# A change to a kernel

A Trainium2 kernel in Tile for eight cores. Each change is traced through the code before it is run; then its result is given, and at the end why.

## The inputs

From the reference program:

~~~python
D_MODEL = 1024
BATCH = 1
SEQ = 2048
DEPTH = 1
GRID_W = 64
CTX_LEN = 256
N_HEADS = 8
HEAD_DIM = 64
D_ATTN = N_HEADS * HEAD_DIM
D_HYENA = 512
HYENA_ORDER = 2
FILTER_HIDDEN = 64
POS_BANDS = 16
POS_FEATS = 1 + 2 * POS_BANDS
DECAY_TARGET = 1e-2
DECAY_FAST_PCT = 0.3
DECAY_SLOW_PCT = 1.5
D_FF = 2816
CONV_WIDTH = 3
WIN_ROWS = 8
WIN_COLS = 16
ROPE_BASE = 10000.0
RMS_EPS = 1e-6
N_BRANCHES = 2
N_MOD = 6
D_IN = 3 * D_ATTN + (HYENA_ORDER + 1) * D_HYENA + N_BRANCHES * D_MODEL
kernel_name = 'hybrid_na_hyena_convffn_dit_block'
~~~

The reference program's inputs, by name, type and shape, before any split over the cores:

~~~text
x: bfloat16 [1, 2048, 1024]
c: bfloat16 [1, 1024]
ctx: bfloat16 [1, 256, 1024]
c_ctx: bfloat16 [1024]
w_mod: bfloat16 [1, 1024, 6144]
b_mod: bfloat16 [1, 6144]
norm_mix_pre: bfloat16 [1, 1024]
norm_mix_post: bfloat16 [1, 1024]
norm_ffn_pre: bfloat16 [1, 1024]
norm_ffn_post: bfloat16 [1, 1024]
w_in: bfloat16 [1, 1024, 5120]
b_in: bfloat16 [1, 5120]
na_rpb: bfloat16 [1, 8, 15, 31]
hy_conv_w: bfloat16 [1, 3, 1536]
hy_conv_b: bfloat16 [1, 1536]
hy_filt_w1: bfloat16 [1, 33, 64]
hy_filt_b1: bfloat16 [1, 64]
hy_filt_w2: bfloat16 [1, 64, 64]
hy_filt_b2: bfloat16 [1, 64]
hy_filt_w3: bfloat16 [1, 64, 1024]
hy_filt_b3: bfloat16 [1, 1024]
hy_sin_freq: bfloat16 [1, 2, 64]
hy_decay: bfloat16 [1, 2, 512]
hy_skip: bfloat16 [1, 512]
w_o_na: bfloat16 [1, 512, 1024]
w_o_hy: bfloat16 [1, 512, 1024]
w_out: bfloat16 [1, 1024, 1024]
ffn_w_up: bfloat16 [1, 1024, 5632]
ffn_conv_w: bfloat16 [1, 3, 5632]
ffn_conv_b: bfloat16 [1, 5632]
ffn_w_down: bfloat16 [1, 2816, 1024]
~~~

## The kernel

This version passes the check below.

~~~python
import math
import ml_dtypes
import numpy as np
import concourse.bass as bass
from concourse import mybir
BF = mybir.dt.bfloat16
F32 = mybir.dt.float32
AF = mybir.ActivationFunctionType
ALU = mybir.AluOpType
AX = mybir.AxisListType
NPBF = ml_dtypes.bfloat16
RG = [list(range(8))]
AXES = ("core_a", "core_b", "hbm")
NEG = -1.0e30
T = 256
W = 290
D = 1024
KD = 8
EPS = 1e-6
DBG = None
def input_shard_spec():
    return {
        "ctx": (None, AXES, None),
        "na_rpb": (None, AXES, None, None),
    }
_CONST_LAYOUT = {}
def _consts():
    two_pi = 2.0 * math.pi
    parts = {}
    parts["ident"] = np.eye(128)
    parts["ones"] = np.ones((128, 128))
    sq, pq, sk, pk = (np.zeros((128, 128)) for _ in range(4))
    for i in range(64):
        sq[i, i] = 1.0
        sk[64 + i, i] = 1.0
        if i % 32 < 16:
            pq[i + 16, i] = -1.0
            pk[64 + i + 16, i] = -1.0
        else:
            pq[i - 16, i] = 1.0
            pk[64 + i - 16, i] = 1.0
    for m in (sq, pq, sk, pk):
        m[:, 64:] = m[:, :64]
    parts["sq"], parts["pq"], parts["sk"], parts["pk"] = sq, pq, sk, pk
    k1 = np.arange(17)
    def stage1(n1s):
        ang = two_pi * np.outer(n1s, k1) / 32.0
        return np.stack([np.sin(ang), np.cos(ang), -np.sin(ang)], axis=1)
    f = stage1(np.arange(16))
    s1z = np.zeros((8, 16, 3, 17, 8))
    for c in range(8):
        s1z[c, :, :, :, c] = f
    parts["s1z"] = s1z.reshape(128, 408)
    f = stage1(np.arange(32)).reshape(2, 16, 3, 17)
    s1k = np.zeros((2, 4, 16, 3, 17, 4))
    for c in range(4):
        s1k[:, c, :, :, :, c] = f
    parts["s1k"] = s1k.reshape(128, 204)
    n1 = np.arange(16)
    e4 = np.zeros((32, 4, 4, 16))
    for j in range(32):
        if j <= 16:
            v = np.cos(two_pi * n1 * j / 32.0) * (1.0 if j in (0, 16) else 2.0)
        else:
            v = -2.0 * np.sin(two_pi * n1 * (j - 16) / 32.0)
        for c in range(4):
            e4[j, c, c, :] = v / 4096.0
    parts["e4"] = e4.reshape(128, 64)
    flip = np.zeros((128, 128))
    for p in range(64):
        flip[p, 63 - p] = 1.0
        flip[p, 64 + 63 - p] = 1.0
    parts["flip"] = flip
    qc = np.arange(64)[:, None]
    kc = np.arange(64)[None, :]
    cs = np.clip(qc - 8, 0, 48)
    m = np.where((kc >= cs) & (kc < cs + 16), 0.0, NEG)
    parts["colmask"] = np.concatenate([m, m], axis=0)
    off = 0
    _CONST_LAYOUT.clear()
    for name, a in parts.items():
        _CONST_LAYOUT[name] = (off, off + a.shape[1])
        off += a.shape[1]
    cb = np.concatenate(list(parts.values()), axis=1).astype(NPBF)
    n2 = np.arange(128)
    k2 = np.arange(128)
    th = two_pi * ((n2[:, None, None] * (k1[None, :, None] + 32 * k2[None, None, :])) % 4096) / 4096.0
    fwd = np.stack([np.cos(th), -np.sin(th)], axis=2).astype(NPBF)
    tht = np.transpose(th, (2, 1, 0))
    inv = np.stack([np.cos(tht), np.sin(tht)], axis=2).astype(NPBF)
    pos = np.arange(2048)
    row = (pos // 64).astype(np.float64)
    col = (pos % 64).astype(np.float64)
    invf = 10000.0 ** (-np.arange(16) / 16.0)
    ang = np.zeros((64, 2048))
    for i in range(64):
        ang[i] = (row if i < 32 else col) * invf[i % 16]
    rope = np.stack([np.cos(ang), np.sin(ang)], axis=1)
    rope = np.concatenate([rope, rope], axis=0).astype(NPBF)
    def feats(p):
        p = p.astype(np.float32)
        t = p / np.float32(2047)
        bands = np.linspace(1e-4, 15, 16).astype(np.float32)
        a = np.float32(2.0 * math.pi / 2048) * p[:, None] * bands[None, :]
        a = a.astype(np.float64)
        return np.concatenate([t[:, None], np.cos(a), -np.sin(a)], axis=1).T
    zf = np.concatenate(
        [feats(pos), feats((2048 - pos) % 2048), np.ones((1, 2048))], axis=0
    ).astype(np.float32)
    edge = np.ones((8, 2), np.float32)
    edge[0, 0] = 0.0
    edge[7, 1] = 0.0
    colf = np.zeros((128, 4), np.float32)
    colf[:, 0] = 1.0
    colf[:64, 0] = 0.125
    colf[:, 1] = np.where(np.arange(128) < 64, -1.0 / 2047, 1.0 / 2047)
    colf[:, 2] = np.where(np.arange(128) < 64, 0.0, -2048.0 / 2047)
    colf[:, 3] = EPS
    pair = np.zeros((128, 128), np.float32)
    for i in range(128):
        pair[i, i % 64] = 1.0
        pair[i, 64 + i % 64] = 1.0
    return dict(cb=cb, fwd=fwd, inv=inv, rope=rope, zf=zf, edge=edge, colf=colf, pair=pair)
def kernel(tc, ins, outs):
    nc = tc.nc
    C = _consts()
    dram = {k: nc.inline_tensor(v, name="cst_" + k) for k, v in C.items()}
    L = dict(_CONST_LAYOUT)
    out = outs[0]
    cst = tc.alloc_tile_pool(name="cst", bufs=1)
    w8p = tc.alloc_tile_pool(name="w8", bufs=4)
    act = tc.alloc_tile_pool(name="act", bufs=1)
    ps = tc.alloc_tile_pool(name="ps", bufs=1, space=bass.MemoryType.PSUM)
    drp = tc.alloc_tile_pool(name="drp", bufs=1, space=bass.MemoryType.DRAM)
    def mm_ps(name, dtype=F32, shape=None):
        return ps.tile(shape or [128, 512], dtype, name=name, tag="mm", bufs=4)
    def big_ps(name):
        return ps.tile([128, 1024], F32, name=name, tag="big", bufs=2)
    def dbg(name, t):
        if DBG is not None:
            DBG(tc, name, t)
    V, S, G, PE = nc.vector, nc.scalar, nc.gpsimd, nc.tensor
    order_ = tc.manual_schedule(engines={
        mybir.EngineType.SP, mybir.EngineType.Pool, mybir.EngineType.PE, mybir.EngineType.DVE, mybir.EngineType.Activation,
    })
    order_.__enter__()
    mall = act.tile([128, 8, 4], F32, name="mall")
    mallB = act.tile([128, 8, 4], F32, name="mallB")
    rAt, rBt, rCt = (act.tile([128, 8, T], BF, name="r" + n, tag="r" + n) for n in "ABC")
    rA, rB, rC = rAt[:], rBt[0:64], rCt[:]
    rV = act.tile([128, 8, 2, 64], BF, name="rV")
    rX = act.tile([64, 8, 32], BF, name="rX")
    rU = drp.tile([32, 8, 64], BF, name="rU")
    YR = act.tile([128, 8, 258], BF, name="YR")
    mid = tc.collective(
        replica_groups=RG, sems=9,
        shared_outs=[mall[:], mallB[:], rA, rB, rC, rV[:], rX[:], rU[:], YR[:]],
    )
    cc = mid.__enter__()
    semi = iter(cc.sems)
    def exchange(dst, src, **pattern):
        sem = next(semi)
        inc = cc.remote_dma_broadcast_einops(dst, src, remote_sem=sem, **pattern)
        cc.wait_inc(sem, inc, acquire=[dst])
    def a2a(dst, src):
        exchange(dst, src, rearrange="R p S f -> S p R f")
    RA_ = cst.tile([16, 128], BF, name="RA_")
    RB_ = cst.tile([120, 128], BF, name="RB_")
    def K(name, p0=0, p1=128):
        a, b = L[name]
        return cbt[p0:p1, a:b]
    ncb = C["cb"].shape[1]
    cbt = cst.tile([128, ncb], BF, name="cbt")
    rows = lambda src: src.rearrange("(a b) -> a b", b=128)
    x = ins["x"]
    xt = act.tile([128, 2, D], BF, name="xt", tag="a1")
    xh = act.tile([34, D], BF, name="xh", tag="xh")
    nc.scalar.dma_start(out=RA_[0:8], in_=rows(ins["c"][0, :]))
    nc.scalar.dma_start(out=RA_[8:16], in_=rows(ins["c_ctx"][:]))
    nc.scalar.dma_start(out=cbt[:, 0:256], in_=dram["cb"][:, 0:256])
    nc.scalar.dma_start(out=xh[1:33, :], in_=ins["ctx"][0])
    colf = cst.tile([128, 4], F32, name="colf")
    nc.scalar.dma_start(out=colf[:], in_=dram["colf"][:])
    pid = nc.sync.partition_id()
    nc.sync.dma_start(out=xt[:], in_=x[0, bass.ds(pid * T, T), :].rearrange("(a p) d -> p a d", p=128))
    wmv = ins["w_mod"][0].rearrange("(k p) n -> p k n", p=128)
    wma = act.tile([128, 8, 256], BF, name="wma", tag="FA")
    nc.sync.dma_start(out=xh[0:1, :], in_=x[0, bass.ds((pid * T + T) % 2048, 1), :])
    nc.sync.dma_start(out=xh[33:34, :], in_=x[0, bass.ds((pid * T + 2047) % 2048, 1), :])
    nc.sync.dma_start(out=wma[:], in_=wmv[:, :, bass.ds(pid * 256, 256)])
    zft = act.tile([67, 2048], F32, name="zft", tag="f8a")
    zf = zft[:]
    nc.sync.dma_start(out=zf, in_=dram["zf"][:])
    nc.sync.dma_start(out=RB_[72:120], in_=rows(ins["b_mod"][0, :]))
    for i, nm in enumerate(("norm_mix_pre", "norm_mix_post", "norm_ffn_pre", "norm_ffn_post")):
        nc.sync.dma_start(out=RB_[40 + 8 * i : 48 + 8 * i], in_=rows(ins[nm][0, :]))
    nc.sync.dma_start(out=RB_[0:40], in_=rows(ins["b_in"][0]))
    ident = K("ident")
    ones = K("ones")
    epsc = colf[:, 3:4]
    w1s = cst.tile([67, 128], BF, name="w1s")
    w2s = cst.tile([128, 128], BF, name="w2s")
    w3s = cst.tile([128, 128], BF, name="w3s")
    sfb = cst.tile([128, 2, 2, 64], BF, name="sfb")
    RC_ = cst.tile([16, 128], BF, name="RC_")
    RD_ = cst.tile([8, 128], BF, name="RD_")
    rp = cst.tile([15, 128], BF, name="rp")
    for t in (w1s, w2s, w3s, RC_, RD_, rp):
        V.memset(t[:], 0.0)
    two = lambda row: row.rearrange("o (e d) -> o e d", e=1)
    halves = lambda row: row.rearrange("o (e d) -> o e d", e=2)
    for l in range(2):
        nc.gpsimd.dma_start(out=sfb[:, l], in_=two(ins["hy_sin_freq"][0, l : l + 1, :]).broadcast_to([128, 2, 64]))
    for d in range(2):
        c0 = 64 * d
        nc.gpsimd.dma_start(out=w1s[33 * d : 33 * d + 33, c0 : c0 + 64], in_=ins["hy_filt_w1"][0])
    nc.gpsimd.dma_start(out=halves(w1s[66:67, :]), in_=two(ins["hy_filt_b1"][0:1, :]).broadcast_to([1, 2, 64]))
    nc.gpsimd.dma_start(out=rp[:, 48:79], in_=ins["na_rpb"][0, 0])
    iot = act.tile([128, 512], F32, name="iot", tag="zr")
    G.iota(iot[:], pattern=[[1, 512]], base=0, channel_multiplier=0, allow_small_or_imprecise_dtypes=True)
    gp = nc.gpsimd.partition_id()
    for d in range(2):
        c0 = 64 * d
        nc.gpsimd.dma_start(out=w2s[c0 : c0 + 64, c0 : c0 + 64], in_=ins["hy_filt_w2"][0])
        nc.gpsimd.dma_start(out=w3s[c0 : c0 + 64, c0 : c0 + 64], in_=ins["hy_filt_w3"][0, :, bass.ds(gp * 64 + 512 * d, 64)])
    nc.gpsimd.dma_start(out=halves(RC_[11:12, :]), in_=two(ins["hy_filt_b2"][0:1, :]).broadcast_to([1, 2, 64]))
    nc.gpsimd.dma_start(out=halves(RC_[12:13, :]), in_=two(ins["hy_sin_freq"][0, 1:2, :]).broadcast_to([1, 2, 64]))
    nc.gpsimd.dma_start(out=halves(RC_[8:9, :]), in_=halves(ins["hy_filt_b3"][0:1, :])[:, :, bass.ds(gp * 64, 64)])
    nc.gpsimd.dma_start(out=halves(RC_[9:10, :]), in_=ins["hy_decay"][0:1, :, bass.ds(gp * 64, 64)])
    nc.gpsimd.dma_start(out=RC_[10:11, 0:64], in_=ins["hy_skip"][0:1, bass.ds(gp * 64, 64)])
    S.preload_act_table_set("natural_log_exp_and_others")
    colA = cst.tile([128, 16], F32, name="colA")
    pt = mm_ps("pt", BF, [128, 1024])
    PE.transpose(pt[:, 0:16], RA_[:], ident[0:16, 0:16])
    V.tensor_copy(colA[:], pt[:, 0:16])
    sg = act.tile([128, 16], F32, name="sg")
    S.activation(sg[:], colA[:], AF.Exp, scale=-1.0)
    V.tensor_scalar(sg[:], sg[:], 1.0, None, ALU.add)
    V.reciprocal(sg[:], sg[:])
    ct = act.tile([128, 2, 8], BF, name="ct")
    V.tensor_tensor(ct[:].rearrange("p a b -> p (a b)"), sg[:], colA[:], ALU.mult)
    xT = act.tile([128, 8, W + 1], BF, name="xT")
    sqx = act.tile([128, 8, W], BF, name="sqx", tag="sq")
    pss = big_ps("pss")
    for k in range(8):
        p = mm_ps("px", BF, [128, 1024])
        for a in range(2):
            PE.transpose(p[:, 128 * a : 128 + 128 * a], xt[:, a, k * 128 : k * 128 + 128], ident)
        PE.transpose(p[:, 256:290], xh[:, k * 128 : k * 128 + 128], ident[0:34, 0:34])
        V.tensor_copy(xT[:, k, 1:291], p[:, 0:290])
        S.activation(sqx[:, k, :], xT[:, k, 1:291], AF.Square)
    pm = mm_ps("pm")
    for i in range(2):
        for k in range(8):
            PE.matmul(pm[:, 2 * i : 2 * i + 2], wma[:, k, i * 128 : i * 128 + 128], ct[:, :, k], start=(k == 0), stop=(k == 7))
    msend = act.tile([128, 4], F32, name="msend")
    V.tensor_copy(msend[:], pm[:, 0:4])
    exchange(mall[:], msend[:], repeat="R p f -> S p R f")
    for k in range(8):
        PE.matmul(pss[:, 0:W], ones, sqx[:, k, :], start=(k == 0), stop=(k == 7))
    w1f = act.tile([67, 128], F32, name="w1f")
    V.scalar_tensor_tensor(w1f[:], w1s[:], 1.0 / (2 * math.pi), sfb[0:67, 0].rearrange("p a b -> p (a b)"), ALU.mult, ALU.mult)
    V.tensor_copy(xT[:, :, 0], xT[:, :, 290])
    rst = act.tile([128, W], F32, name="rst")
    rsb = act.tile([128, W + 1], BF, name="rsb")
    S.activation(rst[:], pss[:, 0:W], AF.Ln, scale=1.0 / D, bias=epsc)
    S.activation(rsb[:, 1:291], rst[:], AF.Exp, scale=-0.5)
    V.tensor_copy(rsb[:, 0:1], rsb[:, 290:291])
    modA = act.tile([128, 16, 2], F32, name="modA")
    modB = act.tile([128, 32], F32, name="modB")
    rpd = drp.tile([15, 128], BF, name="rpd")
    nc.gpsimd.dma_start(out=rpd[:], in_=rp[:])
    cw, cbv = ins["hy_conv_w"], ins["hy_conv_b"]
    for r, lo, c0 in ((0, 1024, 0), (0, 0, 64), (4, 512, 0)):
        nc.gpsimd.dma_start(out=RD_[r : r + 3, c0 : c0 + 64], in_=cw[0, :, bass.ds(gp * 64 + lo, 64)])
        nc.gpsimd.dma_start(out=RD_[r + 3 : r + 4, c0 : c0 + 64], in_=cbv[0:1, bass.ds(gp * 64 + lo, 64)])
    toe = cst.tile([64, 15, 64], BF, name="toe")
    nc.gpsimd.dma_start(out=toe[:], in_=_rd(rpd, 0, [[1, 64], [128, 15], [1, 64]]))
    edge = cst.tile([128, 2], F32, name="edge")
    nc.gpsimd.dma_start(out=edge[:], in_=dram["edge"][bass.ds(gp, 1), :].broadcast_to([128, 2]))
    pair = cst.tile([128, 128], F32, name="pair")
    nc.sync.dma_start(out=pair[:], in_=dram["pair"][:])
    vbias = cst.tile([128, 512], BF, name="vbias")
    nc.sync.dma_start(out=vbias[:], in_=ins["b_in"][0:1, 1024:1536].broadcast_to([128, 512]))
    R2 = cst.tile([128, 128], BF, name="R2")
    R3 = cst.tile([48, 128], BF, name="R3")
    fcw = ins["ffn_conv_w"][0].rearrange("t (a b) -> (t a) b", b=128)
    nc.sync.dma_start(out=R2[:], in_=fcw[0:128])
    nc.sync.dma_start(out=R3[0:4], in_=fcw[128:132])
    nc.sync.dma_start(out=R3[4:48], in_=ins["ffn_conv_b"][0].rearrange("(a b) -> a b", b=128))
    gate = drp.tile([128, 4], F32, name="gate")
    nc.sync.dma_start(out=gate[:], in_=msend[:])
    wi = ins["w_in"][0].rearrange("(k p) n -> p k n", p=128)
    wp = {}
    def load_w(nm, o, parts=1, tag="w8"):
        t = w8p.tile([128, 8, 512], BF, name="w" + nm, tag=tag, bufs=2 if tag == "wx" else None)
        n = 512 // parts
        for h in range(parts):
            nc.sync.dma_start(out=t[:, :, n * h : n * h + n], in_=wi[:, :, 512 * o + n * h : 512 * o + n * h + n])
        wp[nm] = t
    load_w("vh", 5, 2)
    load_w("x0", 3, 2)
    load_w("x1", 4)
    nc.sync.dma_start(out=cbt[:, 256:ncb], in_=dram["cb"][:, 256:ncb])
    load_w("q", 0)
    load_w("k", 1, tag="wx")
    load_w("v", 2, tag="wx")
    ci = act.tile([128, 2, 17, 2, 128], BF, name="ci", tag="ci")
    fwd, inv = ci[:, 0], ci[:, 1]
    nc.sync.dma_start(out=fwd, in_=dram["fwd"][:])
    rope = act.tile([128, 2, 2048], BF, name="rope", tag="f8b")
    gates_n = [0]
    def after(ap):
        t = drp.tile(list(ap.shape), BF, name=f"after{gates_n[0]}")
        gates_n[0] += 1
        nc.sync.dma_start(out=t[:], in_=ap)
    h1t = act.tile([128, 2048], F32, name="h1t", tag="f8b")
    h1 = h1t[:]
    h2 = act.tile([128, 2048], BF, name="h2", tag="a9")
    MAGIC = 12582912.0
    SIN2PI = 6.2831
    b2c = act.tile([128, 3], F32, name="b2c")
    def mlp_post(layer, n, p):
        sl = slice(n * 512, n * 512 + 512)
        rn = act.tile([128, 512], F32, name="rn", tag="rr", bufs=2)
        if layer == 0:
            V.tensor_scalar(rn[:], p, MAGIC, None, ALU.add)
        else:
            V.tensor_scalar(rn[:], p, b2c[:, 0:1], MAGIC, ALU.add, ALU.add)
        V.scalar_tensor_tensor(rn[:], rn[:], MAGIC, p, ALU.subtract, ALU.subtract)
        bias = b2c[:, 1:2] if layer else 0.0
        S.activation((h1 if layer == 0 else h2)[:, sl], rn[:], AF.Sin, scale=-SIN2PI, bias=bias)
    cols = cst.tile([128, 120], F32, name="cols")
    pt = mm_ps("pt2", BF, [128, 1024])
    PE.transpose(pt[:, 0:120], RB_[:], ident[0:120, 0:120])
    V.tensor_copy(cols[:], pt[:, 0:120])
    hT = act.tile([128, 8, W], BF, name="hT", tag="hT")
    pl1 = []
    def l1p(n):
        return pl1[n // 2][:, 512 * (n % 2) : 512 * (n % 2) + 512]
    def l1_mm(n):
        if n % 2 == 0:
            pl1.append(big_ps("pf1"))
        PE.matmul(l1p(n), w1f[:], zf[:, n * 512 : n * 512 + 512], start=True, stop=True)
    for n in range(2):
        l1_mm(n)
    for k in range(8):
        V.tensor_tensor(hT[:, k, :], xT[:, k, 0:W], rsb[:, 0:W], ALU.mult)
    mall_v = mall[:].rearrange("p r (i j) -> p (r i) j", j=2)
    V.tensor_tensor(modA[:], mall_v, cols[:, 72:88].rearrange("p (i o) -> p i o", o=1).broadcast_to([128, 16, 2]), ALU.add)
    mc = act.tile([128, 7, 8], F32, name="mc")
    gpre = cols[:, 40:48]
    V.scalar_tensor_tensor(mc[:, 0], modA[:, 8:16, 0], 1.0, gpre, ALU.add, ALU.mult)
    V.scalar_tensor_tensor(mc[:, 1], modA[:, 8:16, 1], 1.0, gpre, ALU.add, ALU.mult)
    for k in range(8):
        V.tensor_scalar(hT[:, k, 0:258], hT[:, k, 0:258], mc[:, 0, k : k + 1], modA[:, k, 0:1], ALU.mult, ALU.add)
    for n in range(2):
        mlp_post(0, n, l1p(n))
    for k in range(8):
        S.activation(hT[:, k, 258:W], hT[:, k, 258:W], AF.Identity, scale=mc[:, 1, k : k + 1], bias=modA[:, k, 1:2])
    gbh = act.tile([128, 16], F32, name="gbh")
    V.tensor_scalar(gbh[:], cols[:, 24:40], 0.5, None, ALU.mult)
    qb = act.tile([128, 4], F32, name="qb")
    V.tensor_scalar(qb[:], cols[:, 0:4], 0.125, None, ALU.mult)
    dbg("hT", hT)
    sA = act.tile([128, 8, T], BF, name="sA", tag="sA")
    sB = act.tile([64, 8, T], BF, name="sB", tag="sB")
    sC = act.tile([128, 8, T], BF, name="sC", tag="sC")
    sV = act.tile([128, 8, 2, 64], BF, name="sV", tag="xh")
    sX = act.tile([64, 8, 32], BF, name="sX")
    sU = act.tile([32, 8, 64], BF, name="sU")
    def proj(nm, bc, buf, p0, c1, m):
        p = mm_ps("pj")
        for k in range(8):
            PE.matmul(p[:, 1:c1], wp[nm][:, k, m * 128 : m * 128 + 128], hT[:, k, 1:c1], start=(k == 0), stop=(k == 7))
        proj_post(nm, bc, buf, p0, m, p)
    def proj_post(nm, bc, buf, p0, m, p):
        for h in range(2):
            s = 2 * m + h
            pin = slice(64 * h, 64 * h + 64)
            bias = (qb if nm == "q" else cols)[pin, bc + m : bc + m + 1]
            sc = 0.125 if nm == "q" else 1.0
            pairs = [(buf[p0 : p0 + 64, s, :], p[pin, 1:257])]
            if nm == "k":
                pairs.append((sX[:, s, :], p[pin, 258:W]))
            for o_, i_ in pairs:
                if m % 2 == 0:
                    S.activation(o_, i_, AF.Identity, bias=bias, scale=sc)
                elif nm == "q":
                    V.tensor_scalar(o_, i_, sc, bias, ALU.mult, ALU.add)
                else:
                    V.tensor_scalar(o_, i_, bias, None, ALU.add)
    vps = [mm_ps("pj") for _ in range(4)]
    for k in range(8):
        for m in range(4):
            PE.matmul(vps[m][:, 1:257], wp["vh"][:, k, m * 128 : m * 128 + 128], hT[:, k, 1:257], start=(k == 0), stop=(k == 7))
    w2f = act.tile([128, 128], F32, name="w2f")
    for n in (2, 3):
        l1_mm(n)
    for m in range(4):
        proj_post("vh", 20, sC, 0, m, vps[m])
    for n in (2, 3):
        mlp_post(0, n, l1p(n))
    V.scalar_tensor_tensor(w2f[:], w2s[:], 1.0 / (2 * math.pi), sfb[:, 1].rearrange("p a b -> p (a b)"), ALU.mult, ALU.mult)
    colC = cst.tile([128, 16], F32, name="colC")
    pt = mm_ps("pt3", BF, [128, 1024])
    PE.transpose(pt[:, 0:16], RC_[:], ident[0:16, 0:16])
    V.tensor_copy(colC[:], pt[:, 0:16])
    V.scalar_tensor_tensor(b2c[:, 0:1], colC[:, 11:12], 1.0 / (2 * math.pi), colC[:, 12:13], ALU.mult, ALU.mult)
    V.tensor_scalar(b2c[:, 1:2], b2c[:, 0:1], SIN2PI, None, ALU.mult)
    def mlp(n):
        p = mm_ps("pf")
        PE.matmul(p[:], w2f[:], h1[:, n * 512 : n * 512 + 512], start=True, stop=True)
        mlp_post(1, n, p[:])
    for m in range(4):
        proj("x0", 12, sC, 64, 257, m)
        if m >= 2:
            mlp(m - 2)
    a2a(rC, sC[:])
    kk = act.tile([128, 2048], BF, name="kk", tag="cC")
    ksum = act.tile([128, 8], F32, name="ksum")
    def filt(n):
        sl = slice(n * 512, n * 512 + 512)
        ex = act.tile([128, 512], F32, name="ex", tag="rr", bufs=2)
        S.activation(ex[:], iot[:], AF.Exp, scale=dec[:, 1:2], bias=dec[:, 2 + n : 3 + n])
        p = mm_ps("pf3")
        PE.matmul(p[:], w3s[:], h2[:, sl], start=True, stop=True)
        V.scalar_tensor_tensor(kk[:, sl], p[:], colC[:, 8:9], ex[:], ALU.add, ALU.mult)
        if n == 0:
            V.memset(kk[64:128, 0:1], 0.0)
        ab = act.tile([128, 512], BF, name="ab", tag="t2", bufs=2)
        S.activation(ab[:], kk[:, sl], AF.Abs, accum_out=ksum[:, 2 + n : 3 + n])
    for m in range(4):
        proj("x1", 16, sB, 0, 257, m)
        if m == 0:
            after(sB[:, 0, 0:8])
            wmb = w8p.tile([128, 8, 512], BF, name="wmb", tag="w8")
            nc.sync.dma_start(out=wmb[:], in_=wmv[:, :, bass.ds(pid * 512 + 2048, 512)])
            nc.sync.dma_start(out=rope[:], in_=dram["rope"][:])
        if m < 2:
            mlp(m + 2)
    a2a(rB, sB[:])
    S.preload_act_table_set("exp_and_others")
    dec = act.tile([128, 8], F32, name="dec")
    S.activation(dec[:, 0:1], colC[:, 9:10], AF.Abs)
    V.tensor_tensor(dec[:, 1:2], dec[:, 0:1], colf[:, 1:2], ALU.mult)
    V.tensor_tensor(dec[:, 2:3], dec[:, 0:1], colf[:, 2:3], ALU.mult)
    for n in range(1, 4):
        V.scalar_tensor_tensor(dec[:, 2 + n : 3 + n], dec[:, 1:2], 512.0 * n, dec[:, 2:3], ALU.mult, ALU.add)
    for m in range(4):
        proj("q", 0, sA, 0, 257, m)
        if m == 0:
            after(sA[0:64, 0, 0:8])
            load_w("g0", 6)
            load_w("g1", 7)
        filt(m)
    kb = act.tile([128, 2048], BF, name="kb", tag="a3")
    kd = drp.tile([2, 64, 2048], BF, name="kd")
    kr = act.tile([128, 16, 128], BF, name="kr", tag="a4")
    bful = act.tile([128, 15, 64], BF, name="bful")
    bint = act.tile([128, 13, 64], BF, name="bint")
    bed = {i: act.tile([128, 12, 64], BF, name=f"bed{i}") for i in (0, 1, 14, 15)}
    def bias_full(a, b):
        p = mm_ps("pbz")
        n = (b - a) * 64
        PE.matmul(p[:, 0:n], K("flip", 0, 64), toe[:, a:b, :], start=True, stop=True)
        V.tensor_tensor(
            bful[:, a:b, :],
            p[:, 0:n].rearrange("p (j c) -> p j c", c=64),
            K("colmask").rearrange("p (o c) -> p o c", o=1).broadcast_to([128, b - a, 64]),
            ALU.add,
        )
    def bias_edge(i):
        for h in range(2):
            r = 2 * i + h
            o = 7 - r if i < 2 else 31 - r
            V.tensor_copy(bed[i][64 * h : 64 * h + 64, 0:8, :], bful[64 * h : 64 * h + 64, o : o + 8, :])
    for m in range(4):
        proj("k", 4, sA, 64, W, m)
        if m in (1, 2):
            bias_full(*((0, 8), (8, 15))[m - 1])
        elif m == 3:
            V.tensor_reduce(ksum[:, 0:1], ksum[:, 2:6], AX.X, ALU.add)
            pks = mm_ps("pks")
            PE.matmul(pks[:, 0:1], pair[:], ksum[:, 0:1], start=True, stop=True)
    a2a(rA, sA[:])
    a2a(rX[:], sX[:])
    V.reciprocal(ksum[:, 1:2], pks[:, 0:1])
    V.tensor_scalar(kb[:], kk[:], ksum[:, 1:2], None, ALU.mult)
    V.scalar_tensor_tensor(kb[0:64, 0:1], kk[0:64, 0:1], ksum[0:64, 1:2], colC[0:64, 10:11], ALU.mult, ALU.add)
    V.memset(bint[:, 0:9, :], NEG)
    V.memset(bint[:, 9:13, :], 0.0)
    V.tensor_copy(bint[0:64, 0:8, :], bful[0:64, 3:11, :])
    V.tensor_copy(bint[64:128, 1:9, :], bful[64:128, 3:11, :])
    for a, (c0, n) in enumerate(((258, 32), (1, 128), (129, 128))):
        p = mm_ps("pjv")
        for k in range(8):
            PE.matmul(p[0:n, :], hT[:, k, c0 : c0 + n], wp["v"][:, k, :], start=(k == 0), stop=(k == 7))
        dst_ = sV[:, :, a - 1, :] if a else sU[:]
        V.tensor_tensor(
            dst_, p[0:n, :].rearrange("p (s c) -> p s c", s=8),
            vbias[0:n, :].rearrange("p (s c) -> p s c", s=8), ALU.add,
        )
        if a == 0:
            a2a(rU[:], sU[:])
            after(sU[:, 0, 0:8])
            nc.sync.dma_start(out=inv, in_=dram["inv"][:])
    nc.gpsimd.dma_start(out=kd[:].rearrange("d c t -> (d c) t"), in_=kb[:])
    exchange(rV[:].rearrange("p r a c -> p r (a c)"), sV[:].rearrange("p r a c -> p r (a c)"), rearrange="R p S f -> S p R f")
    for d in range(2):
        nc.gpsimd.dma_start(out=kr[64 * d : 64 * d + 64], in_=_rd(kd, d * 64 * 2048, [[128, 64], [4 * 2048, 16], [1, 128]]))
    flat = {n: t.rearrange("p r t -> p (r t)") for n, t in (("A", rA), ("B", rB), ("C", rC))}
    vx = act.tile([128, 2, 64], BF, name="vx")
    for h in range(2):
        nc.sync.dma_start(out=vx[:, h, :], in_=_rd(rU, 256 * h, [[64, 4], [512, 32], [1, 64]]))
    load_w("g2", 8)
    load_w("g3", 9)
    w8v = lambda src: src.rearrange("(k p) n -> p k n", p=128)
    colD = cst.tile([128, 8], F32, name="colD")
    pt = mm_ps("pt5", BF, [128, 1024])
    PE.transpose(pt[:, 0:8], RD_[:], ident[0:8, 0:8])
    V.tensor_copy(colD[:], pt[:, 0:8])
    dg = act.tile([128, 6, 128], BF, name="dg")
    for j in range(6):
        c = j if j < 3 else 1 + j
        V.tensor_scalar(dg[:, j, :], ident, colD[:, c : c + 1], None, ALU.mult)
    cC = act.tile([128, 2048], BF, name="cCt", tag="cC")
    zz = act.tile([64, 2048], BF, name="zz", tag="sB")
    def conv(n):
        for nm, j0, pn in (("C", 0, 128), ("B", 3, 64)):
            p = mm_ps("pcv")
            u = flat[nm]
            t0 = n * 512
            PE.matmul(p[0:pn, :], dg[0:pn, j0 + 1, 0:pn], u[0:pn, t0 : t0 + 512], start=True, stop=False)
            a = 1 if n == 0 else 0
            PE.matmul(p[0:pn, a:512], dg[0:pn, j0, 0:pn], u[0:pn, t0 + a - 1 : t0 + 511], start=False, stop=False)
            b = 511 if n == 3 else 512
            PE.matmul(p[0:pn, 0:b], dg[0:pn, j0 + 2, 0:pn], u[0:pn, t0 + 1 : t0 + b + 1], start=False, stop=True)
            if nm == "C":
                S.activation(cC[:, t0 : t0 + 512], p[:], AF.Identity, bias=colD[:, 3:4])
            else:
                V.scalar_tensor_tensor(zz[:, t0 : t0 + 512], p[0:64, :], colD[0:64, 7:8], cC[0:64, t0 : t0 + 512], ALU.add, ALU.mult)
    for n in range(4):
        conv(n)
    zd = drp.tile([64, 2048], BF, name="zd")
    nc.gpsimd.dma_start(out=zd[:], in_=zz[:])
    zr = act.tile([128, 8, 128], BF, name="zr", tag="zr")
    nc.gpsimd.dma_start(out=zr[:], in_=_rd(zd, 0, [[128, 128], [8 * 2048, 8], [1, 128]]))
    dbg("zz", zz)
    def stage2(src, mats, k0, n, name):
        p = mm_ps(name)
        pv = p[:].rearrange("p (k s c) -> p k s c", k=4, s=2)
        for k in range(n):
            PE.matmul(pv[:, k], mats[:, k0 + k, 0, :], src[:, 1:3, k0 + k, :], start=True, stop=False)
            PE.matmul(pv[:, k], mats[:, k0 + k, 1, :], src[:, 0:2, k0 + k, :], start=False, stop=True)
        return pv
    HA = act.tile([128, 3, 17, 64], BF, name="HA", tag="FA")
    for g in range(0, 16, 2):
        p = mm_ps("pk1")
        for e in range(2):
            PE.matmul(p[:, 204 * e : 204 * e + 204], kr[:, g + e, :], K("s1k"), start=True, stop=True)
        dst_ = HA[:].rearrange("p a b c -> p (a b) c")[:, :, g * 4 : g * 4 + 8].rearrange("p m (e c) -> p e m c", e=2)
        src_ = p[:, 0:408].rearrange("p (e a c) -> p e a c", e=2, c=4)
        if g % 4 == 0:
            S.activation(dst_, src_, AF.Copy)
        else:
            V.tensor_copy(dst_, src_)
    Hs = act.tile([128, 17, 2, 64], BF, name="Hs")
    for k0 in range(0, 17, 4):
        n = min(4, 17 - k0)
        pv = stage2(HA, fwd, k0, n, "pk2")
        if k0 % 8 == 0:
            S.activation(Hs[:, k0 : k0 + n], pv[:, 0:n], AF.Copy)
        else:
            V.tensor_copy(Hs[:, k0 : k0 + n], pv[:, 0:n])
    dbg("Hs", Hs)
    pm = mm_ps("pmb")
    for i in range(4):
        for k in range(8):
            PE.matmul(pm[:, i : i + 1], wmb[:, k, i * 128 : i * 128 + 128], ct[:, 0:1, k], start=(k == 0), stop=(k == 7))
    msendB = act.tile([128, 4], F32, name="msendB")
    V.tensor_copy(msendB[:], pm[:, 0:4])
    exchange(mallB[:], msendB[:], repeat="R p f -> S p R f")
    qr = act.tile([128, 2048], BF, name="qr", tag="a1")
    kr_ = act.tile([128, 2048], BF, name="krt", tag="a3")
    kc = rX[:].rearrange("p r t -> p (r t)")
    def rotate(n):
        sl = slice(n * 512, n * 512 + 512)
        rt = act.tile([128, 2, 512], BF, name="rt", tag="rr", bufs=2)
        V.tensor_tensor(rt[:, 0, :], flat["A"][:, sl], rope[:, 0, sl], ALU.mult)
        V.tensor_tensor(rt[:, 1, :], flat["A"][:, sl], rope[:, 1, sl], ALU.mult)
        for sel, per, dst_ in (("sq", "pq", qr), ("sk", "pk", kr_)):
            p = mm_ps("prt")
            PE.matmul(p[:], K(sel), rt[:, 0, :], start=True, stop=False)
            PE.matmul(p[:], K(per), rt[:, 1, :], start=False, stop=True)
            S.activation(dst_[:, sl], p[:], AF.Copy)
    gt = act.tile([128, 16, 258], BF, name="gt", tag="f8a")
    def gates(j):
        p = mm_ps("pg")
        for k in range(8):
            PE.matmul(p[:, 0:258], wp[f"g{j // 4}"][:, k, (j % 4) * 128 : (j % 4) * 128 + 128], hT[:, k, 0:258], start=(k == 0), stop=(k == 7))
        S.activation(gt[:, j, :], p[:, 0:258], AF.Tanh, scale=0.5, bias=gbh[:, j : j + 1])
        V.tensor_scalar(gt[:, j, :], gt[:, j, :], 0.5, 0.5, ALU.mult, ALU.add)
    gates(0)
    rotate(0)
    for i in (0, 1, 14, 15):
        V.memset(bed[i][:, 8:12, :], 0.0)
        bias_edge(i)
    wov = []
    g2 = drp.tile([128, 8], BF, name="gate2")
    nc.sync.dma_start(out=g2[:], in_=kr_[:, 0:8])
    for h in range(2):
        t = w8p.tile([128, 4, D], BF, name="wov", tag="wx", bufs=2)
        for i, nm in enumerate(("w_o_na", "w_o_hy")):
            nc.sync.dma_start(out=t[64 * i : 64 * i + 64], in_=ins[nm][0].rearrange("(r p) n -> p r n", p=64)[:, 4 * h : 4 * h + 4, :])
        wov.append(t)
    wout = []
    for h in range(2):
        t = w8p.tile([128, 8, 512], BF, name="wout", tag="w8")
        nc.sync.dma_start(out=t[:], in_=w8v(ins["w_out"][0])[:, :, 512 * h : 512 * h + 512])
        wout.append(t)
    vs = rV[:].rearrange("p r a c -> p (r a) c")
    YS = act.tile([128, 8, 258], BF, name="YS", tag="sq")
    V.memset(YS[:, 0, 0:1], 0.0)
    V.memset(YS[:, 7, 257:258], 0.0)
    st_ = {}
    def geom(i):
        inter = 2 <= i <= 13
        k0 = 128 * (i - 2) if inter else (0 if i < 2 else 1536)
        return inter, k0, 576 if inter else 512
    def scores(i):
        inter, k0, nn = geom(i)
        tot = nn + 256
        bt = (bint if inter else bed[i])[:].rearrange("p a b -> p (a b)")
        sp = big_ps("sp")
        q = slice(i * 128, i * 128 + 128)
        PE.matmul(sp[:, 0:512], qr[64:128, q], kr_[64:128, k0 : k0 + 512], start=True, stop=True)
        if inter:
            PE.matmul(sp[:, 512:576], qr[0:64, q], kr_[0:64, k0 + 512 : k0 + 576], start=True, stop=True)
        PE.matmul(sp[:, nn:tot], flat["A"][0:64, q], kc, start=True, stop=True)
        mx = act.tile([128, 4], F32, name="mx", bufs=3)
        pr = act.tile([128, 832], BF, name="pr", bufs=3)
        V.tensor_tensor_reduce(sp[:, 0:tot], sp[:, 0:tot], bt[:, 0:tot], 1.0, -3.0e38, ALU.add, ALU.max, mx[:, 3:4])
        V.tensor_scalar(mx[:, 0:1], mx[:, 3:4], -1.0, None, ALU.mult)
        st_[i] = (sp, mx, pr, tot)
    def soft(i):
        sp, mx, pr, tot = st_[i]
        S.activation(pr[:, 0:tot], sp[:, 0:tot], AF.Exp, bias=mx[:, 0:1], accum_out=mx[:, 1:2])
    def norm(i):
        sp, mx, pr, tot = st_[i]
        V.reciprocal(mx[:, 2:3], mx[:, 1:2])
        V.tensor_scalar(pr[:, 0:tot], pr[:, 0:tot], mx[:, 2:3], None, ALU.mult)
    def chunks_of(i):
        inter, k0, nn = geom(i)
        c = [(c * 128, k0 // 128 + c, 128) for c in range(4)] + [(nn, 16, 128), (nn + 128, 17, 128)]
        return c + ([(512, k0 // 128 + 4, 64)] if inter else [])
    def transp(i):
        pr = st_[i][2]
        pp = mm_ps("pp", BF, [128, 1024])
        for c, (o, _, w) in enumerate(chunks_of(i)):
            PE.transpose(pp[0:w, c * 128 : c * 128 + 128], pr[:, o : o + w], ident)
        pT = act.tile([128, 7, 128], BF, name="pT", bufs=2)
        cp = V.tensor_copy if i % 2 == 0 else (lambda o_, i_: S.activation(o_, i_, AF.Copy))
        cp(pT[:, 0:6, :], pp[:, 0:768].rearrange("p (c q) -> p c q", c=6))
        if geom(i)[0]:
            cp(pT[0:64, 6, :], pp[0:64, 768:896])
        st_[i] = pT
    def values(i):
        pT = st_.pop(i)
        po = mm_ps("po")
        ch = chunks_of(i)
        for c, (o, vt, w) in enumerate(ch):
            PE.matmul(po[0:64, 0:128], (vs[0:w, vt, :] if vt < 16 else vx[0:w, vt - 16, :]), pT[0:w, c, :], start=(c == 0), stop=(c == len(ch) - 1))
        o = 1 + (i % 2) * 128
        S.activation(YS[0:64, i // 2, o : o + 128], po[0:64, 0:128], AF.Copy)
    ZA = act.tile([128, 3, 17, 64], BF, name="ZA", tag="FA")
    def z1(g):
        p = mm_ps("pz1")
        PE.matmul(p[:, 0:408], zr[:, g, :], K("s1z"), start=True, stop=True)
        S.activation(
            ZA[:].rearrange("p a b c -> p (a b) c")[:, :, g * 8 : g * 8 + 8],
            p[:, 0:408].rearrange("p (a c) -> p a c", c=8),
            AF.Copy,
        )
    YA = act.tile([128, 3, 17, 64], BF, name="YA", tag="f8b")
    def z2(k0):
        n = min(4, 17 - k0)
        pv = stage2(ZA, fwd, k0, n, "pz2")
        zs = act.tile([128, 4, 2, 64], BF, name="zs", tag="t1", bufs=3)
        S.activation(zs[:, 0:n], pv[:, 0:n], AF.Copy)
        t1 = act.tile([128, 4, 2, 64], BF, name="tz1", tag="t2", bufs=2)
        t2 = act.tile([128, 4, 2, 64], BF, name="t2", bufs=2)
        hr = Hs[:, k0 : k0 + n, 0:1, :].broadcast_to([128, n, 2, 64])
        hi = Hs[:, k0 : k0 + n, 1:2, :].broadcast_to([128, n, 2, 64])
        G.tensor_tensor(t1[:, 0:n], zs[:, 0:n], hr, ALU.mult)
        G.tensor_tensor(t2[:, 0:n], zs[:, 0:n], hi, ALU.mult)
        G.tensor_tensor(YA[:, 1, k0 : k0 + n, :], t1[:, 0:n, 0, :], t2[:, 0:n, 1, :], ALU.subtract)
        G.tensor_tensor(YA[:, 2, k0 : k0 + n, :], t1[:, 0:n, 1, :], t2[:, 0:n, 0, :], ALU.add)
        G.tensor_scalar(YA[:, 0, k0 : k0 + n, :], YA[:, 2, k0 : k0 + n, :], -1.0, None, ALU.mult)
    Bs = act.tile([128, 16, 32, 4], BF, name="Bs", tag="sA")
    Bv = Bs[:].rearrange("p g j c -> p j g c")
    def z3(k0):
        n = min(4, 17 - k0)
        pv = stage2(YA, inv, k0, n, "pz3")
        S.activation(Bv[:, k0 : k0 + n], pv[:, 0:n, 0, :].rearrange("p k (g c) -> p k g c", c=4), AF.Copy)
        a = 1 if k0 == 0 else 0
        if k0 < 16:
            V.tensor_copy(Bv[:, 16 + k0 + a : 16 + k0 + n], pv[:, a:n, 1, :].rearrange("p k (g c) -> p k g c", c=4))
    BT = act.tile([128, 16, 128], BF, name="BT", tag="a4")
    def z4(h):
        p = mm_ps("pbt", BF, [128, 1024])
        for g in range(8):
            gg = 8 * h + g
            PE.transpose(p[:, g * 128 : g * 128 + 128], Bs[:, gg].rearrange("p j c -> p (j c)"), ident)
        V.tensor_copy(BT[:, 8 * h : 8 * h + 8, :], p[:].rearrange("p (g m) -> p g m", g=8))
    y4 = act.tile([64, 16, 128], BF, name="y4", tag="sB")
    yd = drp.tile([64, 2048], BF, name="yd")
    yc = act.tile([128, 2048], BF, name="yc", tag="sC")
    def z5(q):
        p = mm_ps("py4")
        PE.matmul(p[0:64, :], K("e4"), BT[:, q * 4 : q * 4 + 4, :], start=True, stop=True)
        S.activation(y4[:, q * 4 : q * 4 + 4, :], p[0:64, :].rearrange("p (g m) -> p g m", g=4), AF.Copy)
    def z6():
        nc.sync.dma_start(out=_rd(yd, 0, [[128, 64], [4 * 2048, 16], [1, 128]]), in_=y4[:])
        nc.sync.dma_start(out=yc[64:128, :], in_=yd[:])
    def z7():
        V.tensor_tensor(
            YS[64:128, :, 1:257],
            yc[64:128, :].rearrange("p (s t) -> p s t", s=8),
            cC[64:128, :].rearrange("p (s t) -> p s t", s=8),
            ALU.mult,
        )
    def mods():
        V.tensor_tensor(modB[:], mallB[:].rearrange("p r i -> p (r i)"), cols[:, 88:120], ALU.add)
        V.tensor_tensor(mc[:, 2], modB[:, 0:8], cols[:, 48:56], ALU.mult)
        V.scalar_tensor_tensor(mc[:, 3], modB[:, 16:24], 1.0, cols[:, 56:64], ALU.add, ALU.mult)
        V.tensor_tensor(mc[:, 4], modB[:, 24:32], cols[:, 64:72], ALU.mult)
    def seq(*fs):
        return lambda: [f() for f in fs]
    B = lambda f, *a: (lambda: f(*a))
    nop = lambda: None
    fill = [
        seq(B(rotate, 1), B(z1, 0)),
        seq(*[B(z1, g) for g in range(1, 6)]),
        seq(B(z1, 6), B(z1, 7), B(rotate, 2)),
        seq(B(z2, 0), B(rotate, 3)),
        seq(B(z2, 4), B(gates, 1)),
        seq(B(z2, 8), B(gates, 2)),
        seq(B(z2, 12), B(gates, 3)),
        seq(B(z2, 16), B(gates, 4)),
        seq(B(gates, 5), B(z3, 0)),
        seq(B(z3, 4), B(gates, 6)),
        seq(B(z3, 8), B(gates, 7)),
        seq(B(z3, 12), B(z3, 16), B(gates, 8)),
        seq(B(z4, 0), B(z4, 1), B(gates, 9)),
        seq(*[B(z5, q) for q in range(4)], z6, mods),
        seq(B(gates, 10)),
        seq(B(gates, 11)),
        nop,
        z7,
    ]
    for i in range(18):
        if i < 16:
            scores(i)
        if i >= 2:
            transp(i - 2)
        if 1 <= i < 17:
            norm(i - 1)
        if i < 16:
            soft(i)
        fill[i]()
        if i >= 2:
            values(i - 2)
    V.tensor_copy(YS[:, 1:8, 0], YS[:, 0:7, 256])
    V.tensor_copy(YS[:, 0:7, 257], YS[:, 1:8, 1])
    a2a(YR[:], YS[:])
    mid.__exit__(None, None, None)
    dbg("YR", YR)
    for j in range(12, 16):
        gates(j)
    GR = act.tile([128, D], BF, name="GR", tag="zr")
    mcb = act.tile([128, 8], BF, name="mcb")
    V.tensor_copy(mcb[:], mc[:, 4])
    for h in range(2):
        p = mm_ps("pgr")
        for k in range(4):
            PE.matmul(p[:, k * 128 : k * 128 + 128], mcb[:, 4 * h + k : 4 * h + k + 1].broadcast_to([128, 128]), ident, start=True, stop=True)
        V.tensor_copy(GR[:, 512 * h : 512 * h + 512], p[:])
    fcol = act.tile([128, 176], F32, name="fcol")
    p = mm_ps("pfc", BF, [128, 1024])
    PE.transpose(p[:, 0:128], R2[:], ident)
    PE.transpose(p[:, 128:176], R3[:], ident[0:48, 0:48])
    V.tensor_copy(fcol[:], p[:, 0:176])
    wuv = ins["ffn_w_up"][0].rearrange("(k p) n -> p k n", p=128)
    wdv = ins["ffn_w_down"][0].rearrange("(k p) n -> p k n", p=128)
    def load_up(c):
        wu = w8p.tile([128, 8, 2, 256], BF, name="wu", tag="wx" if c in (2, 3, 8, 9) else "w8", bufs=2 if c in (2, 3, 8, 9) else None)
        nc.sync.dma_start(out=wu[:, :, 0, :], in_=wuv[:, :, 256 * c : 256 * c + 256])
        nc.sync.dma_start(out=wu[:, :, 1, :], in_=wuv[:, :, 2816 + 256 * c : 2816 + 256 * c + 256])
        return wu
    wd = [None] * 22
    def load_dn(j0, n, pool, tag):
        t = pool.tile([128, n, 1024], BF, name="wd", tag=tag)
        nc.sync.dma_start(out=t[:], in_=wdv[:, j0 : j0 + n, :])
        for j in range(n):
            wd[j0 + j] = t[:, j, :]
    NH = 258
    mT = act.tile([128, 8, NH], BF, name="mT", tag="a9")
    pacc = [big_ps("pacc") for _ in range(2)]
    S.preload_act_table_set("natural_log_exp_and_others")
    def merge_k(k):
        pa, pb = mm_ps("pa"), mm_ps("pb")
        for r in range(8):
            PE.matmul(pa[:, 0:NH], wov[r // 4][0:64, r % 4, k * 128 : k * 128 + 128], YR[0:64, r, :], start=(r == 0), stop=(r == 7))
            PE.matmul(pb[:, 0:NH], wov[r // 4][64:128, r % 4, k * 128 : k * 128 + 128], YR[64:128, r, :], start=(r == 0), stop=(r == 7))
        m1 = act.tile([128, 2, NH], BF, name="m1", tag="t2", bufs=2)
        V.tensor_tensor(m1[:, 0, :], pa[:, 0:NH], gt[:, k, :], ALU.mult)
        V.tensor_tensor(m1[:, 1, :], pb[:, 0:NH], gt[:, 8 + k, :], ALU.mult)
        V.tensor_tensor(mT[:, k, :], m1[:, 0, :], m1[:, 1, :], ALU.add)
    def wout_mm(p, j, k):
        PE.matmul(p, wout[j // 4][:, k, (j % 4) * 128 : (j % 4) * 128 + 128], mT[:, k, :], start=(k == 0), stop=(k == 7))
    accj = [pacc[j // 2][:, 512 * (j % 2) : 512 * (j % 2) + NH] for j in range(4)]
    for k in range(8):
        merge_k(k)
        if k >= 2:
            for j in range(4):
                wout_mm(accj[j], j, k - 2)
    for k in (6, 7):
        for j in range(4):
            wout_mm(accj[j], j, k)
    sq = act.tile([128, 8, W], BF, name="sq2", tag="sq")
    oT = act.tile([128, 8, NH], BF, name="oT", tag="a3")
    pss = mm_ps("pss2")
    def post_j(j, p):
        S.activation(sq[:, j, 0:NH], p, AF.Square)
        V.tensor_scalar(oT[:, j, :], p, mc[:, 2, j : j + 1], None, ALU.mult)
    def ss_j(j):
        PE.matmul(pss[:, 0:NH], ones, sq[:, j, 0:NH], start=(j == 0), stop=(j == 7))
    for j in range(4):
        post_j(j, accj[j])
    for j in range(4, 8):
        p = mm_ps("po2")
        for k in range(8):
            wout_mm(p[:, 0:NH], j, k)
        post_j(j, p[:, 0:NH])
        ss_j(j - 4)
    for j in range(4, 8):
        ss_j(j)
    def rstd(pss_, n):
        a = act.tile([128, W], F32, name="rst2", tag="rst")
        b = act.tile([128, W], BF, name="rsb2", tag="rsb")
        S.activation(a[:, 0:n], pss_[:, 0:n], AF.Ln, scale=1.0 / D, bias=epsc)
        S.activation(b[:, 0:n], a[:, 0:n], AF.Exp, scale=-0.5)
        return b
    rb = rstd(pss, NH)
    x2 = act.tile([128, 8, NH], BF, name="x2", tag="sC")
    sq = act.tile([128, 8, W], BF, name="sq3", tag="sq")
    pss = mm_ps("pss3")
    for k in range(8):
        E = G if k in (3, 7) else V
        E.tensor_tensor(oT[:, k, :], oT[:, k, :], rb[:, 0:NH], ALU.mult)
        E.tensor_tensor(x2[:, k, :], oT[:, k, :], xT[:, k, 0:NH], ALU.add)
        S.activation(sq[:, k, 0:NH], x2[:, k, :], AF.Square)
    order = (0, 1, 2, 4, 5, 3, 6, 7)
    for n, k in enumerate(order):
        PE.matmul(pss[:, 0:NH], ones, sq[:, k, 0:NH], start=(n == 0), stop=(n == 7))
    dbg("x2", x2)
    rb = rstd(pss, NH)
    h2T = act.tile([128, 8, NH], BF, name="h2T", tag="hT")
    for k in range(8):
        V.tensor_tensor(h2T[:, k, :], x2[:, k, :], rb[:, 0:NH], ALU.mult)
        V.tensor_scalar(h2T[:, k, :], h2T[:, k, :], mc[:, 3, k : k + 1], modB[:, 8 + k : 9 + k], ALU.mult, ALU.add)
        for c, e in ((0, 0), (257, 1)):
            V.tensor_scalar(h2T[:, k, c : c + 1], h2T[:, k, c : c + 1], edge[:, e : e + 1], None, ALU.mult)
    ggs = [act.tile([128, 8, T], BF, name="gg", tag="r" + n) for n in "BCA"]
    gg = lambda j: ggs[j // 8][:, j % 8, :]
    def up_post(ps2, jt):
        res = []
        for v in range(2):
            col = jt + 22 * v
            p = ps2[v]
            u1 = act.tile([128, T], F32, name="u1", tag="t1", bufs=3)
            S.activation(u1[:], p[:, 1:257], AF.Identity, scale=fcol[:, 44 + col : 45 + col], bias=fcol[:, 132 + col : 133 + col])
            V.scalar_tensor_tensor(u1[:], p[:, 0:256], fcol[:, col : col + 1], u1[:], ALU.mult, ALU.add)
            u2 = act.tile([128, T], BF, name="u2", bufs=3)
            V.scalar_tensor_tensor(u2[:], p[:, 2:258], fcol[:, 88 + col : 89 + col], u1[:], ALU.mult, ALU.add)
            res.append(u2)
        ga = act.tile([128, T], BF, name="ga", bufs=2)
        S.activation(ga[:], res[0][:], AF.Gelu_apprx_tanh)
        V.tensor_tensor(gg(jt), ga[:], res[1][:], ALU.mult)
    x2t = act.tile([128, 2, D], BF, name="x2t", tag="cC")
    for c in range(11):
        wu = load_up(c)
        if c == 1:
            load_dn(0, 8, act, "ci")
        elif c == 3:
            load_dn(8, 4, act, "f8b")
        elif c == 5:
            load_dn(12, 4, act, "f8a")
        elif c == 7:
            load_dn(16, 3, act, "FA")
        elif c == 8:
            load_dn(19, 2, act, "sA")
            load_dn(21, 1, act, "a9")
        if c == 0:
            tiles = [mm_ps("pu") for _ in range(4)]
            for k in range(8):
                for n, t in enumerate(tiles):
                    h, v = n // 2, n % 2
                    PE.matmul(t[:, 0:NH], wu[:, k, v, h * 128 : h * 128 + 128], h2T[:, k, :], start=(k == 0), stop=(k == 7))
            up_post(tiles[0:2], 0)
            up_post(tiles[2:4], 1)
            for a in range(2):
                p = big_ps("px2")[:].bitcast(BF) if False else ps.tile([128, 2048], BF, name="px2", tag="big", bufs=2)
                for k in range(8):
                    PE.transpose(p[:, k * 128 : k * 128 + 128], x2[:, k, 1 + 128 * a : 129 + 128 * a], ident)
                V.tensor_copy(x2t[:, a, :], p[:, 0:1024])
            continue
        for h in range(2):
            jt = 2 * c + h
            tiles = []
            for v in range(2):
                p = mm_ps("pu")
                for k in range(8):
                    PE.matmul(p[:, 0:NH], wu[:, k, v, h * 128 : h * 128 + 128], h2T[:, k, :], start=(k == 0), stop=(k == 7))
                tiles.append(p)
            up_post(tiles, jt)
    pieces = [(0, 0, 512), (0, 512, 512), (1, 0, 256), (1, 256, 256), (1, 512, 256), (1, 768, 256)]
    allo = [w8p.tile([128, 8, 512], BF, name="allo", tag="w8") for _ in range(4)]
    recv = []
    for n, (a, c0, w) in enumerate(pieces):
        if a == 0:
            recv.append(allo[n][:])
        else:
            o = allo[2 + (n - 2) // 2][:].rearrange("p r f -> p (r f)")
            h = (n - 2) % 2
            recv.append(o[:, 2048 * h : 2048 * h + 2048].rearrange("p (r f) -> p r f", r=8))
    S.preload_act_table_set("natural_log_exp_and_others")
    ovs = act.tile([128, 2, D], BF, name="ovs", tag="sB")
    with tc.collective(replica_groups=RG, sems=6, shared_outs=[t[:] for t in allo]) as cc2:
        for a in range(2):
            acc = big_ps(f"acc{a}")
            st = act.tile([128, 6], F32, name="st", bufs=2)
            t0 = act.tile([128, D], BF, name="t0", tag="a4")
            jk = act.tile([128, 512], BF, name="jk", tag="xh")
            for n in range(2):
                sl = slice(n * 512, n * 512 + 512)
                for jt in range(22):
                    PE.matmul(acc[:, sl], gg(jt)[:, a * 128 : a * 128 + 128], wd[jt][:, sl], start=(jt == 0), stop=(jt == 21))
                S.activation(jk[:], acc[:, sl], AF.Square, accum_out=st[:, n : n + 1])
                V.tensor_tensor(t0[:, sl], acc[:, sl], GR[:, sl], ALU.mult)
            V.tensor_tensor(st[:, 2:3], st[:, 0:1], st[:, 1:2], ALU.add)
            S.activation(st[:, 3:4], st[:, 2:3], AF.Ln, scale=1.0 / D, bias=epsc)
            S.activation(st[:, 4:5], st[:, 3:4], AF.Exp, scale=-0.5)
            ov = ovs[:, a]
            for n, (pa_, c0, w) in enumerate(pieces):
                if pa_ != a:
                    continue
                sl = slice(c0, c0 + w)
                S.activation(t0[:, sl], t0[:, sl], AF.Copy, scale=st[:, 4:5])
                V.tensor_tensor(ov[:, sl], t0[:, sl], x2t[:, a, sl], ALU.add)
                inc = cc2.remote_dma_broadcast_einops(recv[n], ov[:, sl], remote_sem=cc2.sems[n], repeat="R p f -> S p R f")
                cc2.wait_inc(cc2.sems[n], inc, acquire=[recv[n]])
                nc.sync.dma_start(out=out[0].rearrange("(r a p) d -> a p r d", r=8, a=2)[a][:, :, sl], in_=recv[n])
    order_.__exit__(None, None, None)
    for pool in (drp, ps, act, w8p, cst):
        pool.release()
def _rd(t, off, ap):
    a = t[:]
    return bass.AP(tensor=a.tensor, offset=a.offset + off, ap=ap)
~~~

## The check

Each version is built for the chip and then run in the instruction-level simulator with its race detector on. The run must end, and the outputs must be finite and agree with the reference within bounds. A version can fail by a data race, a semaphore race, a deadlock, NaN or inf, wrong values, a read of memory that it has not written, or a refusal by the build. The simulator fills memory that was never written with NaN and refuses most reads of bytes that still belong to an earlier tile. Tile gives a tile its slot at its first write; tiles of one tag take their slots in the order in which the code first writes them, while other ready work may be reordered; a deadlock over slots is found when the kernel is built.

## Change 1, to the kernel above

~~~diff
--- before.py
+++ after.py
@@ -3,6 +3,7 @@
 import numpy as np
 import concourse.bass as bass
 from concourse import mybir
+from concourse.libnrt import PhysicalAddress, get_dma_mask_from_physical, logical_to_physical_core_id
 BF = mybir.dt.bfloat16
 F32 = mybir.dt.float32
 AF = mybir.ActivationFunctionType
@@ -937,7 +938,7 @@
             recv.append(o[:, 2048 * h : 2048 * h + 2048].rearrange("p (r f) -> p r f", r=8))
     S.preload_act_table_set("natural_log_exp_and_others")
     ovs = act.tile([128, 2, D], BF, name="ovs", tag="sB")
-    with tc.collective(replica_groups=RG, sems=6, shared_outs=[t[:] for t in allo]) as cc2:
+    with tc.collective(replica_groups=RG, sems=len(pieces), shared_outs=[t[:] for t in allo]) as cc2:
         for a in range(2):
             acc = big_ps(f"acc{a}")
             st = act.tile([128, 6], F32, name="st", bufs=2)
@@ -959,9 +960,23 @@
                 sl = slice(c0, c0 + w)
                 S.activation(t0[:, sl], t0[:, sl], AF.Copy, scale=st[:, 4:5])
                 V.tensor_tensor(ov[:, sl], t0[:, sl], x2t[:, a, sl], ALU.add)
-                inc = cc2.remote_dma_broadcast_einops(recv[n], ov[:, sl], remote_sem=cc2.sems[n], repeat="R p f -> S p R f")
-                cc2.wait_inc(cc2.sems[n], inc, acquire=[recv[n]])
-                nc.sync.dma_start(out=out[0].rearrange("(r a p) d -> a p r d", r=8, a=2)[a][:, :, sl], in_=recv[n])
+        for arm in tc.SwitchCoreId([mybir.EngineType.Pool]):
+            rank = arm.logical % 8
+            first = logical_to_physical_core_id(arm.logical - rank, arm.node_id_4)
+            to = PhysicalAddress.from_phys(first, node_id=arm.node_id_4)
+            for n, (a, c0, w) in enumerate(pieces):
+                cc2.remote_dma(
+                    recv[n][:, rank, :], ovs[:, a, c0 : c0 + w], remote_sem=cc2.sems[n],
+                    pid=to.pnc, routing_id=to.rid,
+                    dma_engine_mask=get_dma_mask_from_physical(int(arm) % 128, first),
+                )
+            if rank == 0:
+                senders = [logical_to_physical_core_id(arm.logical + i, arm.node_id_4) for i in range(8)]
+                inc = sum(get_dma_mask_from_physical(i, first).bit_count() for i in senders)
+                for n in range(len(pieces)):
+                    cc2.wait_inc(cc2.sems[n], inc, acquire=[recv[n]])
+        for n, (a, c0, w) in enumerate(pieces):
+            nc.sync.dma_start(out=out[0].rearrange("(r a p) d -> a p r d", r=8, a=2)[a][:, :, c0 : c0 + w], in_=recv[n])
     order_.__exit__(None, None, None)
     for pool in (drp, ps, act, w8p, cst):
         pool.release()
~~~

### Trace

1. The hunks, in order.
 - Import hunk: adds `PhysicalAddress`, `get_dma_mask_from_physical` and `logical_to_physical_core_id`. No buffer is touched.
 - Collective hunk: `sems=6` becomes `sems=len(pieces)`. The `shared_outs` (four `allo` tiles, tag `w8`) are unchanged.
 - Loop hunk: the per-piece broadcast, wait and output DMA leave the `a` loop. The `ovs` writes stay.
 - New block: `tc.SwitchCoreId([Pool])`, where each arm issues six `remote_dma` into `recv[n][:, rank, :]` of core `first`. Only the arm with `rank == 0` waits on `cc2.sems[n]`.
 - New tail: six `nc.sync.dma_start` from the whole `recv[n]` into `out`, outside the switch.

2. Semaphore count. `pieces` has six entries: two of width 512 for a=0 and four of width 256 for a=1. `len(pieces)` is therefore 6, equal to the old constant, and `cc2.sems[0..5]` each serve one piece.

3. Shapes. For n=0, `allo[0][:]` is [128,8,512], and `recv[0][:, rank, :]` is [128,512]. The source `ovs[:, 0, 0:512]` is [128,512]. For n=3, o=`allo[2]` flattened to 4096, h=1, so elements 2048:4096 become [128,8,256]; the source is `ovs[:, 1, 256:512]`. For n=5, `allo[3]`, h=1, source columns 768:1024. All agree. Each partition spans 128 rows and dim 0 steps one row. Both sides are BF, so no cast arises.

4. Is `ovs` complete before the sends? `V.tensor_tensor(ov[:, sl], t0[:, sl], x2t[:, a, sl], ALU.add)` runs for all six pieces before the switch in program order. With `a=0` it fills columns 0:512 and 512:1024; with `a=1` the four quarters. The Pool sends read tracked tile `ovs`, so Tile orders them after the DVE writes. `ovs` holds both halves separately ([128,2,D]), so a=1 does not overwrite a=0. This closes.

5. Does removing the waits from the `a` loop harm `t0` or `acc`? `t0` (tag `a4`, one slot) in trip a=1 waits for the DVE adds of a=0, which are its last readers. `acc0` and `acc1` take the two `big` slots. Neither depended on the removed broadcasts. No cycle appears.

6. Destination of each send. With logical ids 0 to 7 in one group, rank = logical % 8 and `first` is the physical id of logical - rank. For the arm of rank 0, `first` is itself; for rank 3, logical 3 - 3 = 0; for rank 7, logical 7 - 7 = 0. So every arm names the same core, and slices 0..7 of core 0's `recv[n]` are each written once. No two senders overlap.

7. Count at core 0. The wait takes `inc = sum(get_dma_mask_from_physical(i, first).bit_count() for i in senders)`, over the physical ids of logical 0..7. Each sender uses `get_dma_mask_from_physical(int(arm) % 128, first)`. The same function with the same pair gives the same mask if `int(arm) % 128` is the physical id; the printed lines do not show that conversion. If it holds, the total for a semaphore is the sum of all eight senders' engine bits, so a wait for that sum cannot pass before all have arrived. The Trainium skill's DMA page (DMA: Bandwidth & Descriptors) says each participating engine's last descriptor adds after its data, and that only the full count means all data landed. One semaphore per piece keeps pieces from mixing.

8. Does any core hang? The only waits in the switch belong to rank 0, and they stand behind its sends. The other arms have no `wait_inc`. A deadlock is not shown.

9. Who writes `recv[n]` on cores 1 to 7? Formerly `remote_dma_broadcast_einops(recv[n], ov[:, sl], ..., repeat="R p f -> S p R f")` delivered to every receiver S, so each core's `recv[n]` was filled in all eight slices. Now `pid=to.pnc` with `to` built from `first` sends to core 0 only. No other printed line writes `allo`: it has no memset, no local copy, and no DMA load. On core 3, say, `recv[0]` receives zero of its eight slices, its own slice included, because the arm of rank 3 also sends its data to core 0.

10. Who reads `recv[n]` on cores 1 to 7? The tail is `for n, (a, c0, w) in enumerate(pieces): nc.sync.dma_start(out=out[0]....[:, :, c0 : c0 + w], in_=recv[n])`. It stands outside `if rank == 0` and outside `for arm`, and the switch names only the Pool engine, while this DMA is on SP. Every core therefore executes all six reads, covering the whole of the four `allo` tiles.

11. What do those bytes hold there? Tag `w8` has `bufs=4`. Before `allo` it has carried vh, x0, x1, q, wmb, g0..g3, two `wout` and `wu` for c = 0, 1, 4, 5, 6, 7, 10: 4+1+4+2+7 = 18 tiles. The four `allo` tiles are numbers 19 to 22 and take slots last filled by `wu` tiles. Each is 8*512*2 = 8192 bytes per partition, which `wu` (8*2*256*2 = 8192 bytes) fills completely. So on cores 1 to 7 the read finds `ffn_w_up` weights of an earlier tile, not NaN. The stated simulator refuses a read of bytes that still belong to an earlier tile.

12. Could the first write recorded by the builder hide this? `recv[n]` lies in the collective's `shared_outs` and is named in `acquire=` in the arm of rank 0, so slot assignment and dependency edges exist at build. That only orders instructions; the bytes on core 3 still receive no write. If a simulator rule let the read through, the local `out` would carry stale weights instead of results on seven cores, and could survive only if nothing but core 0's copy mattered. The printed lines do not show how `out` is gathered.

13. Is it instead a race? On cores 1 to 7 no remote write reaches `recv`, so there is no second access to collide with the output DMA. On core 0, `wait_inc(..., acquire=[recv[n]])` precedes the SP read through the tile dependency. The race suspicion closes.

14. Legality elsewhere. Pool issues DMA from SBUF to SBUF and touches no PSUM. The builder's treatment of `remote_dma` arguments is not visible, and a refusal cannot be derived from it.

15. Weighing. Counts, shapes, send order and the core 0 wait hold together. The certain flaw, on every schedule, is the unconditional output DMA on cores 1 to 7, reading `recv` tiles that nothing fills there any more. The forecast is a refused read of another tile's leftover data; wrong values on those cores come second. A pass remains possible only if such reads and those cores' outputs are not examined.

Verdict before the run: it reads memory that it has not written, or goes out of bounds (chance of passing: 23 in 100).

### Result

The version read memory that it had not written, or went out of bounds.

~~~text
concourse.bass_interp.WorkerFailure: Worker process crashed during simulation: 2 (exit code 1), 3 (exit code 1), 4 (exit code 1), 5 (exit code 1), 7 (exit code 1)
Worker 2 raised RuntimeError: Attempt to read data for sbuf tensor allo_3010 (id: 345) accessed memory that's potentially conflicting with
- wu_2612 (line 798, id: 275)
(The other workers' errors are in this exception's `raised`, and on stderr.)
~~~

## Trying a fix

Steps 9 to 11 found it: worker 2 reads `allo_3010` (id 345) over bytes of `wu_2612` (id 275), unfilled there. The output copies must run only where the data lands, rank 0. The switch names only Pool, so Pool issues them in that arm, keeping the gather.

~~~diff
--- before.py
+++ after.py
@@ -976,6 +976,6 @@
                 for n in range(len(pieces)):
                     cc2.wait_inc(cc2.sems[n], inc, acquire=[recv[n]])
-        for n, (a, c0, w) in enumerate(pieces):
-            nc.sync.dma_start(out=out[0].rearrange("(r a p) d -> a p r d", r=8, a=2)[a][:, :, c0 : c0 + w], in_=recv[n])
+                for n, (a, c0, w) in enumerate(pieces):
+                    nc.gpsimd.dma_start(out=out[0].rearrange("(r a p) d -> a p r d", r=8, a=2)[a][:, :, c0 : c0 + w], in_=recv[n])
     order_.__exit__(None, None, None)
     for pool in (drp, ps, act, w8p, cst):
~~~

Ranks 1 to 7 no longer read `recv`. On rank 0 each Pool copy depends on its piece's announced count inside the same arm. Six BF copies need no cast and stay in SBUF and DRAM. The main risk is that the check compares `out` on the other cores, which now stays unwritten; a second is a count or handshake fault of `remote_dma` that the refused read hid. A pass is somewhat more likely than not. Chance of passing: 64 in 100.

The patched version passed the check.

The pass confirms that confining the six output copies to the arm of rank 0 cures the refused read, and that the check accepts `out` written by core 0 alone. The gather and all its sends stay. Given up is the SP queue: the copies now stand behind the sends on Pool. The patched version was not run on a chip.

## Why change 1 failed

The deciding rule, that bytes still belonging to an earlier tile may not be read, is in the check. `cc2.wait_inc` only declares a count, and the join pads the other arms up to the largest, so cores 1 to 7 were let through without data. Before the change, `repeat="R p f -> S p R f"` filled all eight slices on every core. On a chip (not run), the failing version would copy stale weights into `out` on cores 1 to 7; whether `out` there counts is not printed.

The trace in hindsight. The forecast was right, and by the real cause. Steps 9 to 11 decided it, and step 11's count of 18 earlier `w8` tiles holds.

Step 8 is false in "The only waits in the switch belong to rank 0", and step 1 in "Only the arm with `rank == 0` waits": `wait_inc` executes nothing and holds no engine there. What depends on the count is the later SP read of `recv[n]`, after a join that pads it. Step 8's finding of no deadlock still agrees with the result. Step 3 is false as worded in "Each partition spans 128 rows": each operand spans 128 partitions. Nothing rests on that slip.

Step 7 rested on the unprinted meaning of `int(arm) % 128`, and step 12 on how `out` is gathered. The pass of the patched version shows, on the simulator, that the declared count agrees with the sends and that core 0's writes of `out` are enough for the check. The first result settled step 12's doubt whether the read would be let through.

To carry over. When a broadcast becomes a send to one core, check that each read of the receive buffer runs only on a core where the bytes it reads are still filled. A declared wait in one arm does not keep the other cores from running a read after the join.
